# Hybrid attention, retention and product-key expert layer with layer norms

A Trainium2 kernel in raw Bass, and a series of changes to it. Each change is traced through the code, then its result is given.

SP streams inputs, weights and tables into SBUF, and ScalarE, VectorE and Pool split the weights into rounded and remainder parts so that the PE can multiply them in several passes. After the input norm, projections, attention, retention, the mix norm and the product-key selection, Pool gathers the picked rows of `peer_u` and VectorE reduces them against `h`. The PE then multiplies one-hot rows from the `hot` slots into two PSUM banks, eight fills of two tokens in each of eight rounds per tile, and ScalarE copies the banks into `grid`. Finally the grid is multiplied with 128 chunks of `peer_v`, which pass through four raw slots, and VectorE applies the last norm from `gb_last`. Every hand-over between engines is a counted semaphore; `gb_in`, `hot_used`, `hot_full` and `v_in` are the ones that matter most here.

## The inputs

The reference program's inputs, by name, type and shape:

~~~text
x: float32 [1, 256, 2048]
meta_tokens: float32 [16, 2048]
ln_in_g: float32 [2048]
ln_in_b: float32 [2048]
w_in: float32 [1, 2048, 5376]
att_sinks: float32 [1, 16]
w_out: float32 [1, 2048, 2048]
ln_mix_g: float32 [1, 2048]
ln_mix_b: float32 [1, 2048]
peer_wq: float32 [1, 2048, 2048]
peer_subkeys: float32 [1, 8, 2, 128, 128]
peer_u: float32 [1, 16384, 2048]
peer_v: float32 [1, 16384, 2048]
ln_ffn_g: float32 [1, 2048]
ln_ffn_b: float32 [1, 2048]
~~~

## The kernel

This version passes the check below. Parts that the changes do not touch are left out, as marked.

~~~python
import math
from contextlib import ExitStack
import concourse.bass as bass
from concourse import mybir
F32 = mybir.dt.float32
F32R = mybir.dt.float32r
U32 = mybir.dt.uint32
ALU = mybir.AluOpType
ACT = mybir.ActivationFunctionType
AX = mybir.AxisListType
P = 128
D = 2048
KC = D // P
META = 16
TILES = 2
TOK = TILES * P
KEYS = META + TOK
GCOLS = 512
QK = 2
LOADS = KC // QK
LATE = 3 * LOADS // 4
NRAW, NSPLIT = 4, 6
STAGES = 3
AQ_HEADS, AHD = 16, 64
RET_HEADS, RHD = 4, 256
COL_AK = AQ_HEADS * AHD
COL_RET = COL_AK + 4 * AHD
LN_EPS = 1e-5
ALPHA = 2.0 ** 0.25
NEG = -1e30
NORM_TILES = (TILES, 1, TILES, TILES)
PH, TOPK, NKEY = 8, 16, 128
PICKS = PH * TOPK
PARTS = PH
SLOTS = (8, 4)
OCT = 8
TURNS = TOPK // OCT
GROUP = 4
PAIR = GROUP // 2
BANKS = 4
GRID_BANKS = 2
ROUNDS = P // (BANKS * GROUP)
FILLS = BANKS * 2
POOL_FILLS = (1, 4, 7)
HOT_SLOTS = 3
V_RAW, V_SPLIT = 4, 2
C_ROPE_A = 0
C_ROPE_R = C_ROPE_A + 3 * 64
C_MASK = C_ROPE_R + 3 * 256
C_DECAY = C_MASK + 144 + 256
C_END = C_DECAY + RET_HEADS * 2 * TOK
def projection_groups():
    groups = [("aq", 0, 512, (0, 1)), ("aq", 512, 512, (0, 1)), ("akv", COL_AK, 256, (0, 1, 2))]
    width = RET_HEADS * RHD
    for pair in range(2):
        for n, kind in enumerate(("rq", "rk", "rv", "rg")):
            groups.append((kind, COL_RET + n * width + pair * 512, 512,
                           (0, 1) if kind in ("rq", "rg") else (0, 1, 2)))
    return groups
GROUPS = projection_groups()
# ... lines 61 to 85 left out
SCHED = schedule()
# ... lines 87 to 99 left out
        def tile(key, engines):
            self.unit[key] = len(self.readers)
            self.readers.append(tuple(engines))
# ... lines 103 to 140 left out
PLAN = Plan()
def build(nc, x, meta, ln_in_g, ln_in_b, w_in, sinks, w_out, ln_mix_g, ln_mix_b, wq, subkeys,
          peer_u, peer_v, ln_ffn_g, ln_ffn_b, consts, ident_c, iota_c, out):
    with ExitStack() as ctx:
        sem = lambda name: ctx.enter_context(nc.semaphore(name))
        def at(name, shape, offset, dt=F32):
            return nc.alloc_sbuf_tensor_at(name, [P] + shape, dt, offset=offset)
        small = lambda name, shape, dt=F32: ctx.enter_context(nc.sbuf_tensor(name, [P] + shape, dt))
# ... lines 149 to 153 left out
        ids = small("ids", [TILES, PICKS], U32)
        gates = small("gates", [TILES, PICKS])
        sink = small("sink", [AQ_HEADS])
        mx = small("mx", [4, 8])
        gn = small("gn", [2, TILES])
        gsum = small("gsum", [2, PH])
        lot_a = small("lot_a", [BANKS * GROUP])
        lot = [small(f"lot{i}", [3, BANKS * GROUP]) for i in range(2)]
        idq = small("idq", [2, OCT], U32)
        KB = 1024
        r_stream = -(-nc.sbuf_base // 32) * 32
        r_hT = r_stream + 4 * (4 * TOK + 4 * KEYS + 5 * GCOLS)
        r_work = r_hT + 4 * KC * KEYS
# ... lines 167 to 202 left out
        sT = at("sT", [5 * P], r_misc + 10 * KB + 8 * KEYS + 12 * P)
        gated = at("gated", [TILES, RHD], r_misc + 10 * KB + 8 * KEYS + 32 * P)
        r_tail = r_rest + 4 * NKEY * TOK
        grid = at("grid", [NKEY, TOK], r_rest)
        U = [at(f"U{i}", [D], r) for i, r in enumerate((r_tail, r_tail + 8 * KB, r_hT, r_hT + 8 * KB)
                                                      + (r_rest, r_rest + 8 * KB, r_raw + 16 * KB, r_raw + 24 * KB))]
        hot = [[at(f"hot{e}{i}", [2, PAIR, P], r) for i, r in enumerate(places)]
               for e, places in enumerate(((r_tail + 16 * KB, r_tail + 18 * KB, r_tail + 14 * KB),
                                           [r_tail + 8 * KB + 2 * KB * i for i in range(HOT_SLOTS)]))]
        turned = at("turned", [3, P], r_tail + 20 * KB)
        square = at("square", [2, 256], r_tail + 22 * KB)
        alphaI = at("alphaI", [P], r_tail + 20 * KB + 12 * P)
        halves = at("halves", [TILES, 2, PICKS], r_stream + 16 * KB)
        dots = at("dots", [TILES * PICKS], r_hT + 16 * KB)
        v_raw = [at(f"v_raw{i}", [D], r) for i, r in enumerate((r_work, r_qT, r_tail, r_tail + 8 * KB))]
# ... lines 218 to 223 left out
        h_saved = nc.dram_tensor("h_saved", (TOK, D), F32, kind="Internal").ap()
        def psum(name, dt=F32):
            return ctx.enter_context(nc.psum_tensor(name, [P, 512], dt))
        pj = [psum(f"pj{i}") for i in range(4)]
        tb = [psum(f"tb{i}") for i in range(2)]
        db = [psum(f"db{i}") for i in range(2)]
        consts_in = sem("consts_in")
        x_in = [sem(f"x_in{i}") for i in range(3)]
        gb_in = sem("gb_in")
        raw_in = [sem(f"raw_in{i}") for i in range(NRAW)]
        hi_done = sem("hi_done")
        lo_done = {"pool": sem("lo_done_pool"), "dve": sem("lo_done_dve")}
        w_used = sem("w_used")
        saved, back = sem("saved"), sem("back")
        tables_in = sem("tables_in")
        pj_full = sem("pj_full")
        pj_read = {"dve": sem("pj_read_dve"), "act": sem("pj_read_act")}
        t_full, t_hi = sem("t_full"), sem("t_hi")
        t_read = {"dve": sem("t_read_dve"), "act": sem("t_read_act")}
        d_full, d_read = sem("d_full"), sem("d_read")
        stage_full = sem("stage_full")
        dve_step = sem("dve_step")
        act_step, a_step = sem("act_step"), sem("a_step")
        norm_var, norm_sd = sem("norm_var"), sem("norm_sd")
        ln_part, ln_done = sem("ln_part"), sem("ln_done")
        soft_max, soft_exp, soft_prob = sem("soft_max"), sem("soft_exp"), sem("soft_prob")
        ret_gated = sem("ret_gated")
        gate_ready, keys_taken = sem("gate_ready"), sem("keys_taken")
        gvar, gsd = sem("gvar"), sem("gsd")
        picks_ready = sem("picks_ready")
        fexp_in, fexp_out = sem("fexp_in"), sem("fexp_out")
        def rope_tab(kind, b, n):
            half = AHD // 2 if kind[0] == "a" else RHD // 2
            o = (C_ROPE_A if kind[0] == "a" else C_ROPE_R) + b * 2 * half
            return consts_sb[0:n, o:o + half], consts_sb[0:n, o + half:o + 2 * half]
# ... lines 259 to 270 left out
        last_unit += [PLAN.unit[(kind, g, b)] for kind, b in (("out", 1), ("pq", 3)) for g in range(4)]
        def wait_used(eng, n):
            group, q = divmod(n, LOADS)
            if q == LOADS - 1:
                eng.wait_ge(pj_full, last_unit[group] + 1)
            else:
                eng.wait_ge(w_used, group * (LOADS - 1) + q + 1)
        def lo_by(n):
            return "dve" if n >= first_out + 2 * LOADS - 2 else "pool"
        def wait_split(eng, n):
            eng.wait_ge(lo_done[lo_by(n)], sum(lo_by(m) == lo_by(n) for m in range(n + 1)))
        def split_rest(eng, n):
            cols = loads[n][2]
            eng.tensor_tensor(w_lo[:, n % NSPLIT, :, 0:cols], w_raw[:, n % NRAW, :, 0:cols],
                              w_hi[:, n % NSPLIT, :, 0:cols].bitcast(F32), ALU.subtract).then_inc(lo_done[lo_by(n)], 1)
        def wait_t_read(eng, t):
            last, count = PLAN.t_read[t]
            eng.wait_ge(t_read[last], count)
        sub_in_q = [sem(f"sub_in{i}") for i in range(4)]
        u_in = [sem(f"u_in{i}") for i in range(SLOTS[0])]
        u_free = sem("u_free")
        ids_staged = sem("ids_staged")
        slot_seen = sem("slot_seen")
        lot_taken = [sem(f"lot_taken{i}") for i in range(2)]
        gelus, weights, weights_t, turned_ready = sem("gelus"), sem("weights"), sem("weights_t"), sem("turned_ready")
        hot_full, hot_used = [sem(f"hot_full{i}") for i in range(2)], sem("hot_used")
        hot_a = sem("hot_a")
        grid_read = sem("grid_read")
        alpha_ready, seeded = sem("alpha_ready"), sem("seeded")
        v_in = [sem(f"v_in{i}") for i in range(V_RAW)]
        g_rounded = sem("g_rounded")
        v_added = sem("v_added")
        v_rounded, v_split, v_used = sem("v_rounded"), sem("v_split"), sem("v_used")
# ... lines 304 to 310 left out
        fab, fabf = by_half(4).bitcast(U32), by_half(5)
        block = ctx.enter_context(nc.Block())
        @block.sync
        def _(sp):
            sp.dma_start(h[:, 0, :], x[0:P, :]).then_inc(x_in[0], 16)
            sp.dma_start(h[:, 1, :], x[P:TOK, :]).then_inc(x_in[1], 16)
            sp.dma_start(gb[:, 0, :], ln_in_g.partition_broadcast(P)).then_inc(gb_in, 16)
            sp.dma_start(gb[:, 1, :], ln_in_b.partition_broadcast(P)).then_inc(gb_in, 16)
            sp.dma_start(ident[:, :], ident_c).then_inc(consts_in, 16)
            sp.dma_start(xm, meta).then_inc(x_in[2], 16)
            sp.dma_start(iota[:, :], iota_c).then_inc(consts_in, 16)
            sp.dma_start(sink[:, :], sinks.partition_broadcast(P)).then_inc(consts_in, 16)
            for n, (src, c0, cols, q) in enumerate(loads):
                if n >= NRAW:
# ... lines 325 to 334 left out
                if n == first_out + LATE + NSPLIT - 1:
# ... lines 336 to 338 left out
                    for tile in range(TILES):
                        sp.dma_start(h[:, tile, :], h_saved[tile * P:(tile + 1) * P, :]).then_inc(back, 16)
                    sp.dma_start(gb[:, 0, :], ln_mix_g.partition_broadcast(P)).then_inc(gb_in, 16)
                    sp.dma_start(gb[:, 1, :], ln_mix_b.partition_broadcast(P)).then_inc(gb_in, 16)
                if n > first_wq and (n % LOADS == 0 or n == len(loads) - 1):
                    sub = (n - first_wq) // LOADS - (n % LOADS == 0)
# ... lines 345 to 349 left out
            def load_chunk(c, k):
                sp.dma_start(v_raw[k][:, :], peer_v[bass.ts(c, P), :]).then_inc(v_in[k], 16)
            for k in range(V_RAW):
                if k == 0:
# ... lines 354 to 356 left out
                if k == 3:
                    sp.wait_ge(hot_used, 2 + TILES * ROUNDS * FILLS)
                load_chunk(k, k)
            for first, end in ((1, 16), (16, NKEY // V_RAW)):
# ... lines 361 to 364 left out
                if first == 1:
                    sp.wait_ge(v_split, 16)
                    sp.dma_start(gb_last[:, 0, :], ln_ffn_g.partition_broadcast(P)).then_inc(gb_in, 16)
                    sp.dma_start(gb_last[:, 1, :], ln_ffn_b.partition_broadcast(P)).then_inc(gb_in, 16)
            for tile in range(TILES):
                for half in range(2):
                    cols = slice(half * D // 2, (half + 1) * D // 2)
                    sp.wait_ge(ln_part, 4 * (2 * TILES + tile) + 2 * half + 2)
                    sp.dma_start(out[tile * P:(tile + 1) * P, cols], result[:, tile, cols]).then_inc(out_done, 16)
            sp.wait_ge(out_done, 32 * TILES)
        @block.tensor
        def _(pe):
            def unit_bank(u):
                if u >= 4:
                    for e, n in PLAN.freed[u - 4].items():
                        pe.wait_ge(pj_read[e], n)
                return pj[u % 4]
            def t_bank(t):
                if t >= 2:
                    wait_t_read(pe, t - 2)
                return tb[t % 2]
            def d_bank(d):
                if d >= 2:
                    pe.wait_ge(d_read, d - 1)
                return db[d % 2]
# ... lines 390 to 470 left out
                    def pv(pair):
                        wait_t_read(pe, PLAN.t[job][pair])
                        for e in range(2):
                            o = out_bank[64 * e:64 * e + 64, pair * P:(pair + 1) * P]
                            nc.tensor.matmul(o, av[0:n0, 2 if tile == 0 else 0, 64 * g:64 * g + 64],
                                             pT[0:n0, pair % 2, 2 * e, :], start=True, stop=False)
                            last = nc.tensor.matmul(o, av[:, tile, 64 * g:64 * g + 64],
                                                    pT[:, pair % 2, 2 * e + 1, :], start=False, stop=True)
                        return last
# ... lines 480 to 581 left out
            for e in ("act", "dve"):
                pe.wait_ge(t_read[e], max(n for last, n in PLAN.t_read if last == e))
            pe.wait_ge(d_read, sum(map(len, PLAN.d.values())))
            pe.wait_ge(pj_read["act"], PLAN.freed[-1]["act"])
            def seed(tile, c):
                return nc.tensor.matmul(acc[tile][c][:, :], alphaI[:, :], h[:, tile, c * 512:(c + 1) * 512],
                                        start=True, stop=False, skip_group_check=True)
            for tile in range(TILES):
# ... lines 590 to 598 left out
                if tile == 1:
                    for c in range(GRID_BANKS, 4):
                        seed(1, c)
                    pe.wait_ge(turned_ready, TILES)
                    seed(0, 1)
                with pe.Fori(0, ROUNDS) as i:
                    r = i + tile * ROUNDS
                    for b in range(BANKS):
                        pe.wait_ge(grid_read, r * BANKS + b + 1)
                        bank = pj[b % GRID_BANKS]
                        for f in range(2):
                            g = 2 * b + f
                            if tile == 0:
                                pe.wait_ge(hot_full[0], i * FILLS + g + 1)
                                src = hot[0][f]
                            elif g in POOL_FILLS:
                                m = POOL_FILLS.index(g)
                                pe.wait_ge(hot_full[0], i * len(POOL_FILLS) + (ROUNDS * FILLS + m + 1))
                                pe.wait_ge(hot_a, i * len(POOL_FILLS) + m + 1)
                                src = hot[0][m]
                            else:
                                m = sum(x not in POOL_FILLS for x in range(g))
                                pe.wait_ge(hot_full[1], i * (FILLS - len(POOL_FILLS)) + m + 1)
                                src = hot[1][m % HOT_SLOTS]
                            for j in range(PAIR):
# ... lines 624 to 626 left out
                            last.then_inc(hot_used, 1)
            pe.wait_ge(grid_read, GRID_BANKS + TILES * ROUNDS * BANKS)
            for c in range(GRID_BANKS):
                last = seed(1, c)
            last.then_inc(seeded, 1)
            def chunk(c, k):
                pe.wait_ge(v_split, c + 1)
                for tile in range(TILES):
                    cols = slice(tile * P, (tile + 1) * P)
                    for n in range(4):
                        d = slice(n * 512, (n + 1) * 512)
                        for g, v in ((g_hi, v_hi), (g_hi, v_lo), (g_lo, v_hi)):
                            last = nc.tensor.matmul(acc[tile][n][:, :], g[:, k, cols], v[k][:, d],
                                                    start=False, stop=False, skip_group_check=True)
                    last.then_inc(v_added if tile == 0 else v_used, 1)
# ... lines 642 to 645 left out
        def _(act):
            steps = [0]
            def link(ins):
                steps[0] += 1
                ins.then_inc(act_step, 1)
                act.wait_ge(act_step, steps[0])
            def norm_sqrt(n):
                act.wait_ge(norm_var, n + 1)
                sd = rstd[:, 0, 0:NORM_TILES[n]]
                nc.scalar.activation(sd, sd, ACT.Sqrt).then_inc(norm_sd, 1)
            def gate_exp(tile):
                act.wait_ge(fexp_in, (tile + 1) * PARTS)
                nc.scalar.activation(gates[:, tile, :], gates[:, tile, :], ACT.Exp).then_inc(fexp_out, 1)
            rounded = [0]
            def round_weights(until):
                for n in range(rounded[0], min(until, len(loads))):
                    act.wait_ge(raw_in[n % NRAW], 16 * (n // NRAW + 1))
                    if n >= NSPLIT:
                        wait_used(act, n - NSPLIT)
                    cols = loads[n][2]
                    nc.scalar.copy(w_hi[:, n % NSPLIT, :, 0:cols], w_raw[:, n % NRAW, :, 0:cols]).then_inc(hi_done, 1)
                    rounded[0] = n + 1
            for job in SCHED:
# ... lines 669 to 693 left out
                elif kind == "rope":
# ... lines 695 to 706 left out
                    dst = {"aq": lambda: qT[:, 4 * g:4 * g + 4, b * P:(b + 1) * P],
                           "akv": lambda: kT[:, :, k0:k1],
                           "rq": lambda: rqT[:, :, b * P:(b + 1) * P],
                           "rk": lambda: rkT[:, :, k0:k1]}[gk]()
                    nc.scalar.copy(dst, src).then_inc(t_read["act"], 1)
                elif kind == "copy":
                    _, g, b = job
# ... lines 714 to 720 left out
                    if GROUPS[g][0] == "akv":
                        act.wait_ge(pj_read["dve"], PLAN.freed[u]["dve"])
                        nc.scalar.copy(av[0:n, b, :], pj[u % 4][0:n, P:2 * P]).then_inc(pj_read["act"], 1)
                    elif GROUPS[g][0] == "rv":
                        nc.scalar.copy(rv[0:n, b, :], pj[u % 4][0:n, :]).then_inc(pj_read["act"], 1)
                    else:
                        nc.scalar.activation(rg[:, b, :], pj[u % 4][:, :], ACT.Silu).then_inc(pj_read["act"], 1)
                elif kind == "attS":
                    _, g, tile = job
# ... lines 730 to 735 left out
                elif kind == "attO":
                    _, g, tile = job
                    n0 = META if tile == 0 else P
                    for pair, t in enumerate(PLAN.t[job]):
# ... lines 740 to 742 left out
                        if tile == 0:
                            nc.scalar.copy(dst[0:META, :, 0, :], src[0:META, :, 0, :])
                            nc.scalar.copy(dst[:, :, 1, :], src[:, :, 1, :]).then_inc(t_read["act"], 1)
                        else:
                            nc.scalar.copy(dst, src).then_inc(t_read["act"], 1)
                elif kind == "retO":
                    act.wait_ge(gvar, job[1] + 1)
# ... lines 750 to 762 left out
                elif kind == "pq":
                    for b in range(4):
                        u = PLAN.unit[("pq", job[1], b)]
                        act.wait_ge(pj_full, u + 1)
                        nc.scalar.copy(pqT[:, 4 * job[1] + b, :], pj[u % 4][:, 0:TOK]).then_inc(pj_read["act"], 1)
                elif kind == "ps":
                    _, tile, b = job
                    if (tile, b) == (1, 0):
                        act.wait_ge(keys_taken, PARTS)
                    u = PLAN.unit[job]
                    act.wait_ge(pj_full, u + 1)
                    nc.scalar.copy(work[:, b * 512:(b + 1) * 512], pj[u % 4][:, :]).then_inc(pj_read["act"], 1)
            def turn_over(tile):
                act.wait_ge(u_free, SLOTS[0] + (tile + 1) * PICKS)
                d = dots[:, tile * PICKS:(tile + 1) * PICKS]
                nc.scalar.activation(d, d, ACT.Gelu).then_inc(gelus, 1)
                act.wait_ge(weights_t, tile + 1)
                nc.scalar.copy(turned[:, :, :], acc[0][1][:, 0:3 * P].rearrange("p (s t) -> p s t", s=3)
                               ).then_inc(turned_ready, 1)
            def copy_grids(r, first, banks):
                for b in banks:
                    act.wait_ge(hot_used, 2 + r * FILLS + 2 * b + 2)
                    nc.scalar.copy(grid[:, :, bass.ds(first + b * GROUP, GROUP)].rearrange("p a t -> p t a"),
                                   pj[b % GRID_BANKS][:, :].rearrange("p (t a) -> p t a", t=GROUP)).then_inc(grid_read, 1)
            def fill_a(i, m):
                rows_a, f = hot[0][m][:, 0, :, :], POOL_FILLS[m]
                for j in range(PAIR):
                    t = f * PAIR + j
                    last = nc.scalar.activation(rows_a[:, j, :], iota[:, :], ACT.Abs, bias=lot_a[:, t:t + 1], scale=-1.0)
                last.then_inc(a_step, 1)
                act.wait_ge(a_step, i * (len(POOL_FILLS) + 1) + m + 2)
                nc.scalar.activation(rows_a, rows_a, ACT.Relu, bias=1.0, scale=-1.0).then_inc(hot_a, 1)
            gate_exp(0)
            turn_over(0)
            for r in range(ROUNDS):
                if r == ROUNDS - 2:
                    gate_exp(1)
                copy_grids(r, r * BANKS * GROUP, range(BANKS))
            def round_rows(k, loaded, used=None):
                act.wait_ge(v_in[k], loaded * 16)
                if used is not None:
                    act.wait_ge(v_used, used)
                nc.scalar.copy(v_hi[k % V_SPLIT][:, :], v_raw[k][:, :]).then_inc(v_rounded, 1)
            def round_grid(c, k):
                nc.scalar.copy(g_hi[:, k % V_SPLIT, :], grid[:, bass.ds(c, 1), :].rearrange("p a t -> p (a t)")
                               ).then_inc(g_rounded, 1)
            turn_over(1)
            round_rows(0, 1)
            act.wait_ge(turned_ready, TILES)
            with act.Fori(0, ROUNDS) as i:
                nc.scalar.copy(lot_a[:, :], turned[:, 0, bass.ts(i, BANKS * GROUP)]).then_inc(a_step, 1)
                act.wait_ge(a_step, i * (len(POOL_FILLS) + 1) + 1)
                place = i * (BANKS * GROUP) + P
                fill_a(i, 0)
                fill_a(i, 1)
                copy_grids(i + ROUNDS, place, (0,))
                fill_a(i, 2)
                copy_grids(i + ROUNDS, place, range(1, BANKS))
            act.wait_ge(grid_read, GRID_BANKS + TILES * ROUNDS * BANKS)
            round_grid(0, 0)
            for k in range(1, V_RAW):
                if k == 1:
                    act.wait_ge(seeded, 1)
                round_rows(k, 1, k - 1 if k >= V_SPLIT else None)
# ... lines 827 to 833 left out
        def link(ins):
            dve_steps[0] += 1
            ins.then_inc(dve_step, 1)
            nc.vector.wait_ge(dve_step, dve_steps[0])
        def take_lot(eng, lot_, taken, r, i):
            eng.tensor_copy(lot_[:, :, :], turned[:, :, bass.ts(i, BANKS * GROUP)]).then_inc(taken, 1)
            eng.wait_ge(taken, r + 1)
        def fill_hot(eng, lot_, rows_, f, tokens, done, both=True):
            for j in tokens:
                one = lambda s: lot_[:, s, f * PAIR + j:f * PAIR + j + 1]
                if both:
                    eng.tensor_scalar(rows_[:, 0, j, :], iota[:, :], one(0), None, ALU.is_equal)
                last = eng.tensor_scalar(rows_[:, 1, j, :], iota[:, :], one(1), one(2), ALU.is_equal, ALU.mult)
            if tokens[-1] == PAIR - 1:
                last.then_inc(done, 1)
        def norm_rows(number, n=P):
            tiles = slice(0, NORM_TILES[number])
            for tile in range(NORM_TILES[number]):
                last = nc.vector.bn_aggr(mv[0:n, tile, :], stats[0:n, tile, :, :].rearrange("p a b -> p (a b)"))
            link(last)
            if n < P:
                link(nc.vector.memset(rstd[:, 0, tiles], 1.0))
            nc.vector.tensor_scalar_add(rstd[0:n, 0, tiles], mv[0:n, tiles, 1], LN_EPS).then_inc(norm_var, 1)
            nc.vector.wait_ge(norm_sd, number + 1)
            link(nc.vector.reciprocal(rstd[0:n, 1, tiles], rstd[0:n, 0, tiles]))
        def norm_columns(parts, gain_bias, done):
            for dst, src, n, tile, cols in parts:
                last = nc.vector.scalar_tensor_tensor(out=dst, in0=src, scalar=mv[0:n, tile, 0:1],
                                                      in1=gain_bias[0:n, 0, cols], op0=ALU.subtract, op1=ALU.mult)
            link(last)
            for dst, src, n, tile, cols in parts:
                nc.vector.scalar_tensor_tensor(out=dst, in0=dst, scalar=rstd[0:n, 1, tile:tile + 1],
                                               in1=gain_bias[0:n, 1, cols], op0=ALU.mult, op1=ALU.add).then_inc(done, 1)
        @block.vector
        def _(dve):
            def best_keys(tile, part):
# ... lines 870 to 873 left out
                def step(f):
                    for s, m in enumerate(ms):
                        last = f(s, m)
                    link(last)
# ... lines 878 to 882 left out
                both = slice(2 * part, 2 * part + 2)
                nc.vector.tensor_copy(sif[:, both, :], si[:, both, :]).then_inc(keys_taken, 1)
            def picks(tile, part):
                dve.wait_ge(keys_taken, tile * PARTS + part + 1)
                m, m0 = part, 2 * part
                a, b = sv[:, m0, :], sv[:, m0 + 1, :]
# ... lines 889 to 914 left out
            def norm_gates(tile):
                dve.wait_ge(fexp_out, tile + 1)
                gv = by_pick(gates[:, tile, :])
                link(nc.vector.reduce_sum(gsum[:, 0, :], gv, AX.X))
                link(nc.vector.reciprocal(gsum[:, 1, :], gsum[:, 0, :]))
                link(nc.vector.tensor_tensor(gv, gv, gsum[:, 1, :].unsqueeze(2).to_broadcast([P, PH, TOPK]), ALU.mult))
            def rope(src, dst, heads, half, cos, sin, n, twice):
                r = lambda a: a[0:n, 0:heads * 2 * half].rearrange("p (a s c) -> p a s c", a=heads, s=2)
                bc = lambda tab: tab.unsqueeze(1).unsqueeze(1).to_broadcast([n, heads, 2, half])
                a, b = r(ropeA), r(ropeB)
                s4 = src.rearrange("p (a s c) -> p a s c", a=heads, s=2)
                nc.vector.tensor_tensor(a, s4, bc(cos), ALU.mult)
                ins = nc.vector.tensor_tensor(b, s4, bc(sin), ALU.mult)
                ins.then_inc(pj_read["dve"], 1)
                return a, b
            def ln_rest(t, part, src):
                dve.wait_ge(t_hi, PLAN.t_split[t] + 1)
                nc.vector.tensor_tensor(hT_lo[part], src, hT[part].bitcast(F32), ALU.subtract).then_inc(t_read["dve"], 1)
            split = [0]
            def split_weights(until):
                for n in range(split[0], min(until, len(loads))):
                    if lo_by(n) == "dve":
                        dve.wait_ge(hi_done, n + 1)
                        split_rest(nc.vector, n)
                    split[0] = n + 1
            for job in SCHED:
# ... lines 941 to 949 left out
                elif kind == "ln":
                    if job[1] == "in":
                        for tile in range(TILES):
                            dve.wait_ge(x_in[tile], 16)
                            for c in range(4):
                                last = nc.vector.bn_stats(stats[:, tile, c, :], h[:, tile, c * 512:(c + 1) * 512])
                        link(last)
                        norm_rows(0)
                        dve.wait_ge(gb_in, 32)
                    else:
                        norm_rows(2)
                        dve.wait_ge(gb_in, 64)
                    def rests(q):
                        for tile in range(TILES):
                            t = PLAN.t[job][TILES * q + tile]
                            part = (slice(None), slice(4 * q, 4 * q + 4), slice(*spots[tile]))
                            ln_rest(t, part, tb[t % 2][:, :].rearrange("p (k n) -> p k n", k=4))
                    for q in range(4):
                        cols = slice(512 * q, 512 * q + 512)
                        norm_columns([(h[:, tile, cols], h[:, tile, cols], P, tile, cols) for tile in range(TILES)],
                                     gb, ln_part)
                        if q:
                            rests(q - 1)
                    rests(3)
                    if job[1] == "in":
                        dve.wait_ge(x_in[2], 16)
# ... lines 976 to 988 left out
                elif kind == "turn":
# ... lines 990 to 993 left out
                    half = AHD // 2 if gk[0] == "a" else RHD // 2
                    heads = {"aq": 8, "akv": 2, "rq": 2, "rk": 2}[gk]
                    cos, sin = rope_tab(gk, b, n)
                    if g == 0 and b == 0:
                        dve.wait_ge(tables_in, 16)
                    dve.wait_ge(pj_full, u + 1)
                    a, bb = rope(pj[u % 4][0:n, 0:heads * 2 * half], None, heads, half, cos, sin, n, gk == "akv")
                    dve.wait_ge(pj_read["dve"], PLAN.freed[u]["dve"])
                    s = PLAN.stage[job]
                    if s >= STAGES:
                        dve.wait_ge(t_full, PLAN.stage_t[s - STAGES] + 1)
                    st = stage[0:n, s % STAGES, :]
                    if gk == "akv":
# ... lines 1007 to 1016 left out
                elif kind == "attS":
# ... lines 1018 to 1022 left out
                    if n:
                        before = ("attO", (n - 1) // 2, (n - 1) % 2)
                        dve.wait_ge(t_full, PLAN.t[before][3] + 1)
                    for i, d in enumerate(PLAN.d[job]):
                        dve.wait_ge(d_full, d + 1)
# ... lines 1028 to 1108 left out
            for j in range(TILES * PARTS):
                tile = j // PARTS
                after = divmod(j + 2, PARTS) if j + 2 < TILES * PARTS else None
                for turn in range(TURNS):
                    for n in range((j * TURNS + turn) * OCT, (j * TURNS + turn + 1) * OCT):
                        slot = n % SLOTS[tile]
                        row = U[slot][:, :]
                        before = tile * (PICKS // SLOTS[0])
                        dve.wait_ge(u_in[slot], (before + (n - tile * PICKS) // SLOTS[tile] + 1) * 16)
                        nc.vector.tensor_tensor_reduce(out=row, in0=row, in1=h[:, tile, :], scale=1.0,
                                                       scalar=0.0, op0=ALU.mult, op1=ALU.add,
# ... lines 1120 to 1128 left out
                if after:
                    picks(*after)
            dve.wait_ge(turned_ready, 2)
            mine = [f for f in range(FILLS) if f not in POOL_FILLS]
            with dve.Fori(0, ROUNDS) as i:
                take_lot(nc.vector, lot[1], lot_taken[1], i, i)
                for m, f in enumerate(mine):
                    last = max(x for x in range(len(mine)) if x % HOT_SLOTS == m % HOT_SLOTS)
                    before = mine[m - HOT_SLOTS] if m >= HOT_SLOTS else mine[last] - FILLS
                    dve.wait_ge(hot_used, i * FILLS + (2 + ROUNDS * FILLS + before + 1))
                    fill_hot(nc.vector, lot[1], hot[1][m % HOT_SLOTS], f, range(PAIR), hot_full[1])
                dve.wait_ge(hot_full[1], (i + 1) * len(mine))
            def split_chunk(c, k):
                dve.wait_ge(v_rounded, c + 1)
                nc.vector.tensor_tensor(v_lo[k % V_SPLIT][:, :], v_raw[k][:, :], v_hi[k % V_SPLIT][:, :].bitcast(F32),
                                        ALU.subtract)
                dve.wait_ge(g_rounded, c + 1)
                nc.vector.tensor_tensor(g_lo[:, k % V_SPLIT, :], grid[:, bass.ds(c, 1), :].rearrange("p a t -> p (a t)"),
                                        g_hi[:, k % V_SPLIT, :].bitcast(F32), ALU.subtract).then_inc(v_split, 1)
# ... lines 1148 to 1150 left out
            for tile in range(TILES):
                dve.wait_ge((v_added, v_used)[tile], NKEY)
                for c in range(4):
                    last = nc.vector.bn_stats(stats[:, tile, c, :], acc[tile][c][:, :])
            link(last)
            norm_rows(3)
            dve.wait_ge(gb_in, 96)
            for tile in range(TILES):
                for half in range(2):
                    groups = [(c, slice(512 * c, 512 * c + 512)) for c in (2 * half, 2 * half + 1)]
                    norm_columns([(result[:, tile, cols], acc[tile][c][:, :], P, tile, cols) for c, cols in groups],
                                 gb_last, ln_part)
        @block.gpsimd
        def _(pool):
            for n in range(len(loads)):
                if lo_by(n) == "pool":
                    pool.wait_ge(hi_done, n + 1)
                    split_rest(nc.gpsimd, n)
            nc.gpsimd.engine_nop().then_inc(u_free, SLOTS[0])
            nc.gpsimd.engine_nop().then_inc(hot_used, 2)
            nc.gpsimd.engine_nop().then_inc(grid_read, GRID_BANKS)
            ids_flat = ids[:, :, :].rearrange("p t n -> p (t n)")
            def gather(n, turn, k, slots):
                pool.wait_ge(u_free, n * OCT + (k + 1 + SLOTS[0] - slots))
                nc.gpsimd.sem_inc(slot_seen, 1)
                nc.gpsimd.indirect_dma_start(
                    out=U[k % slots][:, :], out_offset=None, in_=peer_u,
                    in_offset=bass.IndirectOffsetOnAxis(ap=idq[:, turn, k:k + 1], axis=0)
                ).then_inc(u_in[k % slots], 16)
            for tile in range(TILES):
                with pool.Fori(0, PARTS) as i:
                    part = i + tile * PARTS
                    pool.wait_ge(picks_ready, part + 1)
                    for turn in range(TURNS):
                        n = part * TURNS + turn
                        nc.gpsimd.tensor_copy(idq[:, turn, :], ids_flat[:, bass.ts(n, OCT)]).then_inc(ids_staged, 1)
                        pool.wait_ge(ids_staged, n + 1)
                        for k in range(OCT):
                            if tile == 0 and turn == 0 and k == 2:
                                pool.wait_ge(pj_full, PLAN.unit[("pq", 3, 3)] + 1)
                            gather(n, turn, k, SLOTS[tile])
                            if tile == 1:
                                if turn == 0 and k == 0:
                                    pool.wait_ge(turned_ready, 1)
                                    take_lot(nc.gpsimd, lot[0], lot_taken[0], i, i)
                                f = turn * (OCT // PAIR) + k // PAIR
                                if k % PAIR == 0:
                                    pool.wait_ge(hot_used, i * FILLS + f + 1)
                                    nc.gpsimd.sem_inc(slot_seen, 1)
                                fill_hot(nc.gpsimd, lot[0], hot[0][f % 2], f, (k % PAIR,), hot_full[0])
                    if tile == 1:
                        pool.wait_ge(hot_full[0], (i + 1) * FILLS)
                        nc.gpsimd.sem_inc(slot_seen, 1)
            pool.wait_ge(turned_ready, 2)
            with pool.Fori(0, ROUNDS) as i:
                take_lot(nc.gpsimd, lot[0], lot_taken[0], i + ROUNDS, i)
                for m, f in enumerate(POOL_FILLS):
                    pool.wait_ge(hot_used, i * FILLS + (2 + ROUNDS * FILLS - FILLS + f + 1))
                    nc.gpsimd.sem_inc(slot_seen, 1)
                    fill_hot(nc.gpsimd, lot[0], hot[0][m], f, range(PAIR), hot_full[0], both=False)
                pool.wait_ge(hot_full[0], i * len(POOL_FILLS) + (ROUNDS * FILLS + len(POOL_FILLS)))
                nc.gpsimd.sem_inc(slot_seen, 1)
def constants():
    import numpy as np
    f = np.float32
    c = np.zeros((P, C_END), f)
    for b, first in ((0, META), (1, META + P), (2, 0)):
        pos = (first + np.arange(P)).astype(f)
        for dh, o in ((AHD, C_ROPE_A), (RHD, C_ROPE_R)):
            inv = f(10000.0) ** (-np.arange(0, dh, 2, dtype=f) / f(dh))
            ang = (pos[:, None] * inv[None, :]).astype(f)
            w = dh // 2
            c[:, o + b * dh:o + b * dh + w] = np.cos(ang.astype(np.float64))
            c[:, o + b * dh + w:o + (b + 1) * dh] = np.sin(ang.astype(np.float64))
    i = np.arange(P)[:, None]
    for o, lo, keys, tile in ((C_MASK, 0, META + P, 0), (C_MASK + META + P, META, TOK, 1)):
        diff = (META + tile * P + i) - (lo + np.arange(keys)[None, :])
        c[:, o:o + keys] = np.where((diff >= 0) & (diff < 128), 0.0, NEG)
    q = np.arange(TOK)[None, :]
    for hd in range(RET_HEADS):
        g = 1.0 - 2.0 ** (-5.0 - hd)
        own = np.where(q - i >= 0, g ** np.maximum(q - i, 0).astype(np.float64), 0.0)
        met = g ** (q + META - i).astype(np.float64)
        o = C_DECAY + hd * 2 * TOK
        c[:, o:o + TOK] = own * RHD ** -0.5
        c[:, o + TOK:o + 2 * TOK] = met * RHD ** -0.5
    return c, np.eye(P, dtype=f), np.tile(np.arange(P, dtype=f), (P, 1))
def kernel(x, meta_tokens, ln_in_g, ln_in_b, w_in, att_sinks, w_out, ln_mix_g, ln_mix_b,
# ... lines 1239 to 1255 left out
    for name, value in given.items():
        arrays["in_" + name] = a = np.ascontiguousarray(value)
        args.append(nc.dram_tensor("in_" + name, a.shape, mybir.dt.from_np(a.dtype), kind="ExternalInput").ap())
    out = nc.dram_tensor("layer_out", (TOK, D), F32, kind="ExternalOutput").ap()
# ... lines 1260 to 1263 left out
~~~

## The check

Each version is built for the chip and then run in the instruction-level simulator with its race detector on. The run must end, and the outputs must be finite and agree with the reference within bounds. A version can fail by a data race (a PSUM bank conflict among them), a semaphore race, a deadlock, NaN or inf, wrong values, a read of memory that it has not written, or a refusal by the build. The simulator fills memory that was never written with NaN and refuses most reads of bytes that still belong to an earlier tile.

## Change 1, to the kernel above

~~~diff
--- before.py
+++ after.py
@@ -41,7 +41,7 @@
 GRID_BANKS = 2
 ROUNDS = P // (BANKS * GROUP)
 FILLS = BANKS * 2
-POOL_FILLS = (1, 4, 7)
+POOL_FILLS = (3, 7)
 HOT_SLOTS = 3
 V_RAW, V_SPLIT = 4, 2
 C_ROPE_A = 0
@@ -157,7 +157,6 @@
         mx = small("mx", [4, 8])
         gn = small("gn", [2, TILES])
         gsum = small("gsum", [2, PH])
-        lot_a = small("lot_a", [BANKS * GROUP])
         lot = [small(f"lot{i}", [3, BANKS * GROUP]) for i in range(2)]
         idq = small("idq", [2, OCT], U32)
         KB = 1024
@@ -294,7 +293,6 @@
         lot_taken = [sem(f"lot_taken{i}") for i in range(2)]
         gelus, weights, weights_t, turned_ready = sem("gelus"), sem("weights"), sem("weights_t"), sem("turned_ready")
         hot_full, hot_used = [sem(f"hot_full{i}") for i in range(2)], sem("hot_used")
-        hot_a = sem("hot_a")
         grid_read = sem("grid_read")
         alpha_ready, seeded = sem("alpha_ready"), sem("seeded")
         v_in = [sem(f"v_in{i}") for i in range(V_RAW)]
@@ -614,7 +612,6 @@
                             elif g in POOL_FILLS:
                                 m = POOL_FILLS.index(g)
                                 pe.wait_ge(hot_full[0], i * len(POOL_FILLS) + (ROUNDS * FILLS + m + 1))
-                                pe.wait_ge(hot_a, i * len(POOL_FILLS) + m + 1)
                                 src = hot[0][m]
                             else:
                                 m = sum(x not in POOL_FILLS for x in range(g))
@@ -779,25 +776,17 @@
                 act.wait_ge(weights_t, tile + 1)
                 nc.scalar.copy(turned[:, :, :], acc[0][1][:, 0:3 * P].rearrange("p (s t) -> p s t", s=3)
                                ).then_inc(turned_ready, 1)
-            def copy_grids(r, first, banks):
-                for b in banks:
+            def copy_grids(r, tile, first):
+                for b in range(BANKS):
                     act.wait_ge(hot_used, 2 + r * FILLS + 2 * b + 2)
                     nc.scalar.copy(grid[:, :, bass.ds(first + b * GROUP, GROUP)].rearrange("p a t -> p t a"),
                                    pj[b % GRID_BANKS][:, :].rearrange("p (t a) -> p t a", t=GROUP)).then_inc(grid_read, 1)
-            def fill_a(i, m):
-                rows_a, f = hot[0][m][:, 0, :, :], POOL_FILLS[m]
-                for j in range(PAIR):
-                    t = f * PAIR + j
-                    last = nc.scalar.activation(rows_a[:, j, :], iota[:, :], ACT.Abs, bias=lot_a[:, t:t + 1], scale=-1.0)
-                last.then_inc(a_step, 1)
-                act.wait_ge(a_step, i * (len(POOL_FILLS) + 1) + m + 2)
-                nc.scalar.activation(rows_a, rows_a, ACT.Relu, bias=1.0, scale=-1.0).then_inc(hot_a, 1)
             gate_exp(0)
             turn_over(0)
             for r in range(ROUNDS):
                 if r == ROUNDS - 2:
                     gate_exp(1)
-                copy_grids(r, r * BANKS * GROUP, range(BANKS))
+                copy_grids(r, 0, r * BANKS * GROUP)
             def round_rows(k, loaded, used=None):
                 act.wait_ge(v_in[k], loaded * 16)
                 if used is not None:
@@ -808,16 +797,8 @@
                                ).then_inc(g_rounded, 1)
             turn_over(1)
             round_rows(0, 1)
-            act.wait_ge(turned_ready, TILES)
             with act.Fori(0, ROUNDS) as i:
-                nc.scalar.copy(lot_a[:, :], turned[:, 0, bass.ts(i, BANKS * GROUP)]).then_inc(a_step, 1)
-                act.wait_ge(a_step, i * (len(POOL_FILLS) + 1) + 1)
-                place = i * (BANKS * GROUP) + P
-                fill_a(i, 0)
-                fill_a(i, 1)
-                copy_grids(i + ROUNDS, place, (0,))
-                fill_a(i, 2)
-                copy_grids(i + ROUNDS, place, range(1, BANKS))
+                copy_grids(i + ROUNDS, 1, i * (BANKS * GROUP) + P)
             act.wait_ge(grid_read, GRID_BANKS + TILES * ROUNDS * BANKS)
             round_grid(0, 0)
             for k in range(1, V_RAW):
@@ -838,11 +819,10 @@
         def take_lot(eng, lot_, taken, r, i):
             eng.tensor_copy(lot_[:, :, :], turned[:, :, bass.ts(i, BANKS * GROUP)]).then_inc(taken, 1)
             eng.wait_ge(taken, r + 1)
-        def fill_hot(eng, lot_, rows_, f, tokens, done, both=True):
+        def fill_hot(eng, lot_, rows_, f, tokens, done):
             for j in tokens:
                 one = lambda s: lot_[:, s, f * PAIR + j:f * PAIR + j + 1]
-                if both:
-                    eng.tensor_scalar(rows_[:, 0, j, :], iota[:, :], one(0), None, ALU.is_equal)
+                eng.tensor_scalar(rows_[:, 0, j, :], iota[:, :], one(0), None, ALU.is_equal)
                 last = eng.tensor_scalar(rows_[:, 1, j, :], iota[:, :], one(1), one(2), ALU.is_equal, ALU.mult)
             if tokens[-1] == PAIR - 1:
                 last.then_inc(done, 1)
@@ -1133,8 +1113,7 @@
             with dve.Fori(0, ROUNDS) as i:
                 take_lot(nc.vector, lot[1], lot_taken[1], i, i)
                 for m, f in enumerate(mine):
-                    last = max(x for x in range(len(mine)) if x % HOT_SLOTS == m % HOT_SLOTS)
-                    before = mine[m - HOT_SLOTS] if m >= HOT_SLOTS else mine[last] - FILLS
+                    before = mine[m - HOT_SLOTS] if m >= HOT_SLOTS else mine[m - HOT_SLOTS + len(mine)] - FILLS
                     dve.wait_ge(hot_used, i * FILLS + (2 + ROUNDS * FILLS + before + 1))
                     fill_hot(nc.vector, lot[1], hot[1][m % HOT_SLOTS], f, range(PAIR), hot_full[1])
                 dve.wait_ge(hot_full[1], (i + 1) * len(mine))
@@ -1207,7 +1186,7 @@
                 for m, f in enumerate(POOL_FILLS):
                     pool.wait_ge(hot_used, i * FILLS + (2 + ROUNDS * FILLS - FILLS + f + 1))
                     nc.gpsimd.sem_inc(slot_seen, 1)
-                    fill_hot(nc.gpsimd, lot[0], hot[0][m], f, range(PAIR), hot_full[0], both=False)
+                    fill_hot(nc.gpsimd, lot[0], hot[0][m], f, range(PAIR), hot_full[0])
                 pool.wait_ge(hot_full[0], i * len(POOL_FILLS) + (ROUNDS * FILLS + len(POOL_FILLS)))
                 nc.gpsimd.sem_inc(slot_seen, 1)
 def constants():
~~~

The change has Pool alone build both rows of the second tile's fills 3 and 7, removing ScalarE's `fill_a`, `lot_a` and `hot_a`, and rewrites the DVE's `before`. Two things are to be checked: whether every Pool write to `hot[0][m]` follows the PE's last read of that slot, and whether `before` names the latest earlier fill in the same `hot[1]` slot.

`POOL_FILLS` has two entries, so Pool writes fill 3 into `hot[0][0]` and fill 7 into `hot[0][1]`. Its wait works out to `hot_used` at `i * 8 + 59 + f`. With 2 preset and 64 increments from tile 0, that is the PE's read of the same fill one round earlier. In round 0 fill 3 asks for only 62, while `hot[0][0]` is last read by tile 0's fill 62, which makes the count 65. Here `pool.wait_ge(turned_ready, 2)` orders the write: ScalarE, whose queue is strict FIFO by the Trainium skill ("PSUM — Partial Sum Buffer"), issues `turn_over(1)` behind copies that waited for 66. Fill 7 itself asks for 66. Every write finds its slot read.

`mine` is 0, 1, 2, 4, 5, 6, and slots repeat every three entries. For `m` of 3 to 5, `before` is `mine[m - 3]`. For `m` of 0 to 2 it is `mine[m + 3] - 8`, or -4, -3, -2: fills 4, 5, 6 of the preceding round. Both are the latest fills in that slot, and the PE indexes `hot[1][m % HOT_SLOTS]` by the same `m`.

Verdict: it passes the check.

Result: the version passed the check.

## Change 2, on top of change 1

~~~diff
--- before.py
+++ after.py
@@ -205,9 +205,8 @@
         grid = at("grid", [NKEY, TOK], r_rest)
         U = [at(f"U{i}", [D], r) for i, r in enumerate((r_tail, r_tail + 8 * KB, r_hT, r_hT + 8 * KB)
                                                       + (r_rest, r_rest + 8 * KB, r_raw + 16 * KB, r_raw + 24 * KB))]
-        hot = [[at(f"hot{e}{i}", [2, PAIR, P], r) for i, r in enumerate(places)]
-               for e, places in enumerate(((r_tail + 16 * KB, r_tail + 18 * KB, r_tail + 14 * KB),
-                                           [r_tail + 8 * KB + 2 * KB * i for i in range(HOT_SLOTS)]))]
+        hot = [[at(f"hot{e}{i}", [2, PAIR, P], r + 2 * KB * i) for i in range(n)]
+               for e, n, r in ((0, 2, r_tail + 16 * KB), (1, HOT_SLOTS, r_tail + 8 * KB))]
         turned = at("turned", [3, P], r_tail + 20 * KB)
         square = at("square", [2, 256], r_tail + 22 * KB)
         alphaI = at("alphaI", [P], r_tail + 20 * KB + 12 * P)
@@ -242,7 +241,7 @@
         d_full, d_read = sem("d_full"), sem("d_read")
         stage_full = sem("stage_full")
         dve_step = sem("dve_step")
-        act_step, a_step = sem("act_step"), sem("a_step")
+        act_step = sem("act_step")
         norm_var, norm_sd = sem("norm_var"), sem("norm_sd")
         ln_part, ln_done = sem("ln_part"), sem("ln_done")
         soft_max, soft_exp, soft_prob = sem("soft_max"), sem("soft_exp"), sem("soft_prob")
@@ -1133,7 +1132,7 @@
                     last = nc.vector.bn_stats(stats[:, tile, c, :], acc[tile][c][:, :])
             link(last)
             norm_rows(3)
-            dve.wait_ge(gb_in, 96)
+            dve.wait_ge(gb_in, 64)
             for tile in range(TILES):
                 for half in range(2):
                     groups = [(c, slice(512 * c, 512 * c + 512)) for c in (2 * half, 2 * half + 1)]
~~~

The change lays out `hot` by a base and a count per engine, with two slots in `hot[0]`, drops `a_step`, and lowers the final `gb_in` wait from 96 to 64. Two things are to be checked: whether every use of `hot[0]` stays within its two slots, and whether both `gb_last` loads have landed before the last `norm_columns` calls read them.

`hot[0]` is indexed in four places: the PE's `hot[0][f]` with `f` in `range(2)`, its `hot[0][m]`, Pool's `hot[0][f % 2]`, and Pool's `hot[0][m]`. `POOL_FILLS` is (3, 7), so `m` is 0 or 1. A slot is 2 KB: `hot[0]` fills 16 to 20 KB past `r_tail`, ending where `turned` starts, and `hot[1]` fills 8 to 14 KB. All four uses stay within two slots.

Three pairs of loads add 32 each to `gb_in`, and the mix norm already waited for 64, so the last wait no longer covers the `gb_last` pair. SP issues that pair before the chunk pass that starts at 16. Each chunk load spans 128 partitions, hence 16 engines. By the Trainium skill ("DMA: Bandwidth & Descriptors") an engine's increment lands only after all its earlier writes, so a full `v_in` count from that pass means `gb_last` has landed. `round_rows` waits for that count, then `v_rounded`, `v_split` and `v_used` carry it on. VectorE waits for `v_used` at 128 before `norm_rows(3)`, so its reads of `gb_last` are ordered.

Verdict: it passes the check.

Result: the version passed the check.

## Change 3, on top of change 2

~~~diff
--- before.py
+++ after.py
@@ -228,6 +228,7 @@
         consts_in = sem("consts_in")
         x_in = [sem(f"x_in{i}") for i in range(3)]
         gb_in = sem("gb_in")
+        gb_half_in = [sem(f"gb_half_in{i}") for i in range(2)]
         raw_in = [sem(f"raw_in{i}") for i in range(NRAW)]
         hi_done = sem("hi_done")
         lo_done = {"pool": sem("lo_done_pool"), "dve": sem("lo_done_dve")}
@@ -246,7 +247,7 @@
         ln_part, ln_done = sem("ln_part"), sem("ln_done")
         soft_max, soft_exp, soft_prob = sem("soft_max"), sem("soft_exp"), sem("soft_prob")
         ret_gated = sem("ret_gated")
-        gate_ready, keys_taken = sem("gate_ready"), sem("keys_taken")
+        keys_taken = sem("keys_taken")
         gvar, gsd = sem("gvar"), sem("gsd")
         picks_ready = sem("picks_ready")
         fexp_in, fexp_out = sem("fexp_in"), sem("fexp_out")
@@ -311,8 +312,9 @@
         def _(sp):
             sp.dma_start(h[:, 0, :], x[0:P, :]).then_inc(x_in[0], 16)
             sp.dma_start(h[:, 1, :], x[P:TOK, :]).then_inc(x_in[1], 16)
-            sp.dma_start(gb[:, 0, :], ln_in_g.partition_broadcast(P)).then_inc(gb_in, 16)
-            sp.dma_start(gb[:, 1, :], ln_in_b.partition_broadcast(P)).then_inc(gb_in, 16)
+            for half, cols in enumerate((slice(0, D // 2), slice(D // 2, D))):
+                sp.dma_start(gb[:, 0, cols], ln_in_g[cols].partition_broadcast(P)).then_inc(gb_half_in[half], 16)
+                sp.dma_start(gb[:, 1, cols], ln_in_b[cols].partition_broadcast(P)).then_inc(gb_half_in[half], 16)
             sp.dma_start(ident[:, :], ident_c).then_inc(consts_in, 16)
             sp.dma_start(xm, meta).then_inc(x_in[2], 16)
             sp.dma_start(iota[:, :], iota_c).then_inc(consts_in, 16)
@@ -897,7 +899,7 @@
                 link(nc.vector.reduce_sum(gsum[:, 0, :], gv, AX.X))
                 link(nc.vector.reciprocal(gsum[:, 1, :], gsum[:, 0, :]))
                 link(nc.vector.tensor_tensor(gv, gv, gsum[:, 1, :].unsqueeze(2).to_broadcast([P, PH, TOPK]), ALU.mult))
-            def rope(src, dst, heads, half, cos, sin, n, twice):
+            def rope(src, heads, half, cos, sin, n):
                 r = lambda a: a[0:n, 0:heads * 2 * half].rearrange("p (a s c) -> p a s c", a=heads, s=2)
                 bc = lambda tab: tab.unsqueeze(1).unsqueeze(1).to_broadcast([n, heads, 2, half])
                 a, b = r(ropeA), r(ropeB)
@@ -934,10 +936,9 @@
                                 last = nc.vector.bn_stats(stats[:, tile, c, :], h[:, tile, c * 512:(c + 1) * 512])
                         link(last)
                         norm_rows(0)
-                        dve.wait_ge(gb_in, 32)
                     else:
                         norm_rows(2)
-                        dve.wait_ge(gb_in, 64)
+                        dve.wait_ge(gb_in, 32)
                     def rests(q):
                         for tile in range(TILES):
                             t = PLAN.t[job][TILES * q + tile]
@@ -945,6 +946,8 @@
                             ln_rest(t, part, tb[t % 2][:, :].rearrange("p (k n) -> p k n", k=4))
                     for q in range(4):
                         cols = slice(512 * q, 512 * q + 512)
+                        if job[1] == "in" and q % 2 == 0:
+                            dve.wait_ge(gb_half_in[q // 2], 32)
                         norm_columns([(h[:, tile, cols], h[:, tile, cols], P, tile, cols) for tile in range(TILES)],
                                      gb, ln_part)
                         if q:
@@ -976,7 +979,7 @@
                     if g == 0 and b == 0:
                         dve.wait_ge(tables_in, 16)
                     dve.wait_ge(pj_full, u + 1)
-                    a, bb = rope(pj[u % 4][0:n, 0:heads * 2 * half], None, heads, half, cos, sin, n, gk == "akv")
+                    a, bb = rope(pj[u % 4][0:n, 0:heads * 2 * half], heads, half, cos, sin, n)
                     dve.wait_ge(pj_read["dve"], PLAN.freed[u]["dve"])
                     s = PLAN.stage[job]
                     if s >= STAGES:
@@ -1112,7 +1115,8 @@
             with dve.Fori(0, ROUNDS) as i:
                 take_lot(nc.vector, lot[1], lot_taken[1], i, i)
                 for m, f in enumerate(mine):
-                    before = mine[m - HOT_SLOTS] if m >= HOT_SLOTS else mine[m - HOT_SLOTS + len(mine)] - FILLS
+                    last = max(x for x in range(len(mine)) if x % HOT_SLOTS == m % HOT_SLOTS)
+                    before = mine[m - HOT_SLOTS] if m >= HOT_SLOTS else mine[last] - FILLS
                     dve.wait_ge(hot_used, i * FILLS + (2 + ROUNDS * FILLS + before + 1))
                     fill_hot(nc.vector, lot[1], hot[1][m % HOT_SLOTS], f, range(PAIR), hot_full[1])
                 dve.wait_ge(hot_full[1], (i + 1) * len(mine))
~~~

The change loads the input norm's `gb` in column halves on `gb_half_in`, lowers the mix norm's `gb_in` wait to 32, removes `gate_ready` and two `rope` arguments, and rewrites `before`. Two things are to be checked: whether each read of `gb` follows the landing of the columns it uses, and whether `gb_in` at 32 and 64 stands for the mix and `gb_last` loads.

Each half of `gb` is written by two loads, row 0 and row 1 of the same 1024 columns, and both add 16 to that half's `gb_half_in`. A count of 32 therefore means that both have landed. `norm_columns` at `q` 0 and 1 reads columns 0 to 1023, behind the wait on `gb_half_in[0]`; at `q` 2 and 3 it reads 1024 to 2047, behind the wait on `gb_half_in[1]`. VectorE's queue is in order, so whatever it reads from `gb` after the loop stands behind both waits.

With the input pair gone, `gb_in` counts the two mix loads, 32, and then the two `gb_last` loads, 64. The mix norm waits for 32 and the last norm for 64, each the full sum of its own and earlier loads. The `gb_last` pair is issued behind `sp.wait_ge(v_split, 16)`, and VectorE raises `v_split` only after its job loop, so that pair cannot fill the mix count.

`rope` is called with the six arguments that it now takes. `last` is 3, 4 or 5 for `m` of 0, 1 or 2, the entry three places on, so `before` keeps its slot.

Verdict: it passes the check.

Result: the version passed the check.

## Change 4, on top of change 2

~~~diff
--- before.py
+++ after.py
@@ -228,6 +228,7 @@
         consts_in = sem("consts_in")
         x_in = [sem(f"x_in{i}") for i in range(3)]
         gb_in = sem("gb_in")
+        gb_half_in = [sem(f"gb_half_in{i}") for i in range(2)]
         raw_in = [sem(f"raw_in{i}") for i in range(NRAW)]
         hi_done = sem("hi_done")
         lo_done = {"pool": sem("lo_done_pool"), "dve": sem("lo_done_dve")}
@@ -311,8 +312,9 @@
         def _(sp):
             sp.dma_start(h[:, 0, :], x[0:P, :]).then_inc(x_in[0], 16)
             sp.dma_start(h[:, 1, :], x[P:TOK, :]).then_inc(x_in[1], 16)
-            sp.dma_start(gb[:, 0, :], ln_in_g.partition_broadcast(P)).then_inc(gb_in, 16)
-            sp.dma_start(gb[:, 1, :], ln_in_b.partition_broadcast(P)).then_inc(gb_in, 16)
+            for half, cols in enumerate((slice(0, D // 2), slice(D // 2, D))):
+                sp.dma_start(gb[:, 0, cols], ln_in_g[cols].partition_broadcast(P)).then_inc(gb_half_in[half], 16)
+                sp.dma_start(gb[:, 1, cols], ln_in_b[cols].partition_broadcast(P)).then_inc(gb_half_in[half], 16)
             sp.dma_start(ident[:, :], ident_c).then_inc(consts_in, 16)
             sp.dma_start(xm, meta).then_inc(x_in[2], 16)
             sp.dma_start(iota[:, :], iota_c).then_inc(consts_in, 16)
@@ -897,7 +899,7 @@
                 link(nc.vector.reduce_sum(gsum[:, 0, :], gv, AX.X))
                 link(nc.vector.reciprocal(gsum[:, 1, :], gsum[:, 0, :]))
                 link(nc.vector.tensor_tensor(gv, gv, gsum[:, 1, :].unsqueeze(2).to_broadcast([P, PH, TOPK]), ALU.mult))
-            def rope(src, dst, heads, half, cos, sin, n, twice):
+            def rope(src, heads, half, cos, sin, n):
                 r = lambda a: a[0:n, 0:heads * 2 * half].rearrange("p (a s c) -> p a s c", a=heads, s=2)
                 bc = lambda tab: tab.unsqueeze(1).unsqueeze(1).to_broadcast([n, heads, 2, half])
                 a, b = r(ropeA), r(ropeB)
@@ -934,10 +936,9 @@
                                 last = nc.vector.bn_stats(stats[:, tile, c, :], h[:, tile, c * 512:(c + 1) * 512])
                         link(last)
                         norm_rows(0)
-                        dve.wait_ge(gb_in, 32)
                     else:
                         norm_rows(2)
-                        dve.wait_ge(gb_in, 64)
+                        dve.wait_ge(gb_in, 32)
                     def rests(q):
                         for tile in range(TILES):
                             t = PLAN.t[job][TILES * q + tile]
@@ -945,6 +946,8 @@
                             ln_rest(t, part, tb[t % 2][:, :].rearrange("p (k n) -> p k n", k=4))
                     for q in range(4):
                         cols = slice(512 * q, 512 * q + 512)
+                        if job[1] == "in" and q % 2 == 0:
+                            dve.wait_ge(gb_half_in[q // 2], 32)
                         norm_columns([(h[:, tile, cols], h[:, tile, cols], P, tile, cols) for tile in range(TILES)],
                                      gb, ln_part)
                         if q:
@@ -976,7 +979,7 @@
                     if g == 0 and b == 0:
                         dve.wait_ge(tables_in, 16)
                     dve.wait_ge(pj_full, u + 1)
-                    a, bb = rope(pj[u % 4][0:n, 0:heads * 2 * half], None, heads, half, cos, sin, n, gk == "akv")
+                    a, bb = rope(pj[u % 4][0:n, 0:heads * 2 * half], heads, half, cos, sin, n)
                     dve.wait_ge(pj_read["dve"], PLAN.freed[u]["dve"])
                     s = PLAN.stage[job]
                     if s >= STAGES:
@@ -1112,7 +1115,8 @@
             with dve.Fori(0, ROUNDS) as i:
                 take_lot(nc.vector, lot[1], lot_taken[1], i, i)
                 for m, f in enumerate(mine):
-                    before = mine[m - HOT_SLOTS] if m >= HOT_SLOTS else mine[m - HOT_SLOTS + len(mine)] - FILLS
+                    last = max(x for x in range(len(mine)) if x % HOT_SLOTS == m % HOT_SLOTS)
+                    before = mine[m - HOT_SLOTS] if m >= HOT_SLOTS else mine[last] - FILLS
                     dve.wait_ge(hot_used, i * FILLS + (2 + ROUNDS * FILLS + before + 1))
                     fill_hot(nc.vector, lot[1], hot[1][m % HOT_SLOTS], f, range(PAIR), hot_full[1])
                 dve.wait_ge(hot_full[1], (i + 1) * len(mine))
~~~

The change splits the input norm's `gb` loads into column halves signalled on `gb_half_in`, sets the mix norm's `gb_in` wait to 32, trims `rope`'s arguments and rewrites `before`. Two things are to be checked: whether the remaining `gb_in` waits of 32 and 64 match the loads still counted there, and whether the `gb_half_in` waits cover every input-norm read of `gb`.

Four loads are left on `gb_in`: `ln_mix_g` and `ln_mix_b` into `gb`, then `ln_ffn_g` and `ln_ffn_b` into `gb_last`. At 16 each they bring it to 32 and then to 64. The mix norm waits for 32 and the last norm for 64. SP issues the second pair only after `v_split` reaches 16, and `split_chunk`, which raises it, runs after VectorE's job loop with the mix norm in it. So 32 at the mix norm comes from the mix pair alone, and 64 needs all four loads. Both values match.

In the loop over `q`, the input norm's reads take 512 columns per `q`. For `q` 0 the wait is `gb_half_in[0]` at 32, and the two loads on it fill columns 0 to 1023 of rows 0 and 1; that also covers `q` 1. For `q` 2 the wait is `gb_half_in[1]` at 32, for columns 1024 to 2047, and it covers `q` 3. VectorE works its queue in order, so no read passes its wait.

`rope` and its call agree on six arguments. In `before`, `last` picks entries 3, 4, 5 for `m` 0, 1, 2, the final users of the three slots.

Verdict: it passes the check.

Result: the version passed the check.
